# A change to a kernel

A Trainium2 kernel in raw Bass. Each change is traced through the code before it is run; then its result is given, and at the end why.

## The inputs

From the reference program:

~~~python
D_MODEL = 1024
BATCH = 1
SEQ = 256
DEPTH = 2
GMLP_GROUPS = 8
GMLP_GROUP_DIM = 64
GMLP_WIDTH = GMLP_GROUPS * GMLP_GROUP_DIM
CHUNK = 128
MLA_HEADS = 8
QK_NOPE_DIM = 64
QK_ROPE_DIM = 32
V_HEAD_DIM = 64
Q_LORA_RANK = 384
KV_LORA_RANK = 256
QK_HEAD_DIM = QK_NOPE_DIM + QK_ROPE_DIM
MLA_WIDTH = MLA_HEADS * V_HEAD_DIM
ROPE_THETA = 10000.0
Q_BLOCK = 128
IN_SPLITS = (
    GMLP_WIDTH,
    2 * GMLP_WIDTH,
    2 * GMLP_WIDTH + Q_LORA_RANK,
    2 * GMLP_WIDTH + Q_LORA_RANK + KV_LORA_RANK,
    2 * GMLP_WIDTH + Q_LORA_RANK + KV_LORA_RANK + QK_ROPE_DIM,
    2 * GMLP_WIDTH + Q_LORA_RANK + KV_LORA_RANK + QK_ROPE_DIM + D_MODEL,
)
IN_TOTAL = 2 * GMLP_WIDTH + Q_LORA_RANK + KV_LORA_RANK + QK_ROPE_DIM + 2 * D_MODEL
DENSE_FF = 2752
N_EXPERTS = 8
TOP_K = 2
EXPERT_FF = 3584
MOE_BLOCK = 128
N_DENSE = (DEPTH + 1) // 2
N_MOE = DEPTH // 2
EPS = 1e-6
kernel_name = "hybrid_gmlp_mla_moe_block"
_drawn_inputs = setup_inputs
def setup_inputs(seed: int = 0) -> dict:
    key = jax.random.key(seed)
    ks = iter(jax.random.split(key, 32))
    L, D = DEPTH, D_MODEL
    def nrm(shape, scale):
        return jax.random.normal(next(ks), shape, jnp.float32) * scale
    return {
        "x": nrm((BATCH, SEQ, D), 1.0),
        "c": nrm((BATCH, D), 1.0),
        "positions": jnp.broadcast_to(jnp.arange(SEQ, dtype=jnp.int32)[None, :], (BATCH, SEQ)),
        "ada_w": nrm((L, D, 6 * D), D ** -0.5),
        "ada_b": nrm((L, 6 * D), 0.02),
        "norm_mix_pre": 1.0 + nrm((L, D), 0.05),
        "norm_mix_post": 1.0 + nrm((L, D), 0.05),
        "norm_ffn_pre": 1.0 + nrm((L, D), 0.05),
        "norm_ffn_post": 1.0 + nrm((L, D), 0.05),
        "w_in": nrm((L, D, IN_TOTAL), D ** -0.5),
        "gmlp_ln_g": 1.0 + nrm((L, GMLP_WIDTH), 0.05),
        "gmlp_ln_b": nrm((L, GMLP_WIDTH), 0.02),
        "gmlp_ws": nrm((L, GMLP_GROUPS, CHUNK, CHUNK), CHUNK ** -0.5),
        "gmlp_bs": 1.0 + nrm((L, GMLP_GROUPS, CHUNK), 0.02),
        "mla_q_norm": 1.0 + nrm((L, Q_LORA_RANK), 0.05),
        "mla_w_uq": nrm((L, Q_LORA_RANK, MLA_HEADS * QK_HEAD_DIM), Q_LORA_RANK ** -0.5),
        "mla_kv_norm": 1.0 + nrm((L, KV_LORA_RANK), 0.05),
        "mla_w_ukv": nrm((L, KV_LORA_RANK, MLA_HEADS * (QK_NOPE_DIM + V_HEAD_DIM)), KV_LORA_RANK ** -0.5),
        "w_branch_a": nrm((L, GMLP_WIDTH, D), GMLP_WIDTH ** -0.5),
        "w_branch_b": nrm((L, MLA_WIDTH, D), MLA_WIDTH ** -0.5),
        "w_out": nrm((L, D, D), D ** -0.5),
        "ffn_w_gate": nrm((N_DENSE, D, DENSE_FF), D ** -0.5),
        "ffn_w_up": nrm((N_DENSE, D, DENSE_FF), D ** -0.5),
        "ffn_w_down": nrm((N_DENSE, DENSE_FF, D), DENSE_FF ** -0.5),
        "moe_router": nrm((N_MOE, D, N_EXPERTS), D ** -0.5),
        "moe_router_bias": nrm((N_MOE, N_EXPERTS), 0.01),
        "moe_w1": nrm((N_MOE, N_EXPERTS, D, EXPERT_FF), D ** -0.5),
        "moe_w3": nrm((N_MOE, N_EXPERTS, D, EXPERT_FF), D ** -0.5),
        "moe_w2": nrm((N_MOE, N_EXPERTS, EXPERT_FF, D), EXPERT_FF ** -0.5),
    }
def setup_inputs(seed=0):
    import zlib
    import numpy as np
    out = dict(_drawn_inputs(seed))
    spreads = {}
    factors = {'mla_q_norm': 5.888, 'gmlp_ln_b': 2.67}
    for name, (base, spread) in spreads.items():
        noise = np.random.default_rng([zlib.crc32(name.encode()), seed]).standard_normal(out[name].shape)
        drawn = base * np.exp(spread * noise) if base else spread * noise
        out[name] = __import__('jax').numpy.asarray(drawn.astype(out[name].dtype))
    for name, factor in factors.items():
        out[name] = (out[name] * factor).astype(out[name].dtype)
    return out
~~~

## The kernel

This version passes the check below. Parts that the changes do not touch are left out, as marked.

~~~python
from contextlib import ExitStack
import numpy as np
import concourse.bass as bass
from concourse import mybir
P = 128
D = 1024
SEQ = 256
T = SEQ // P
K = D // P
L = 2
GROUPS, GDIM = 8, 64
GW = GROUPS * GDIM
# ... lines 13 to 22 left out
FF_TILES = [(g, c) for g, w in enumerate(FF_SIZES) for c in range((w + P - 1) // P)]
# ... lines 24 to 28 left out
EXPERTS = 8
# ... lines 30 to 35 left out
NRAW, NHIGH, NLOW = 5, 5, 4
EXTRA = 2
# ... lines 38 to 45 left out
i32 = mybir.dt.int32
ALU = mybir.AluOpType
ACT = mybir.ActivationFunctionType
AX = mybir.AxisListType.X
# ... lines 50 to 63 left out
UNIT_AT = {u: i for i, u in enumerate(UNIT_ORDER)}
# ... lines 65 to 80 left out
def ffn_chunks():
    out = []
    for j, w in enumerate(FF_SIZES):
        at = FF_SIZES[:j].count(w)
        for kind in ("fg", "fu"):
# ... lines 86 to 90 left out
CHUNK = {name: s for s, (name, _, _, _) in enumerate(WEIGHTS)}
# ... lines 92 to 99 left out
def stream():
    out = [("first", 0, k) for k in range(K)]
    for s in range(PLAIN, NW):
        for a, (_, _, at) in enumerate(ADA_AT):
# ... lines 104 to 108 left out
RAW_OF = {(kind, n, q): r for r, (kind, n, q) in enumerate(STREAM)}
NR = len(STREAM)
def raw_ring():
    out, free, fills, last = [], list(range(NRAW)), [0] * (NRAW + EXTRA), [None] * (NRAW + EXTRA)
    for r in range(NR + ITEMS * PER_ITEM):
        c = r - NR
        if c == JOIN:
            free = list(range(NRAW, NRAW + EXTRA)) + free
        slot = free.pop(0)
        if not (slot >= NRAW and c >= LEAVE):
# ... lines 119 to 126 left out
RING = raw_ring()
LAST_IN = [max(r for r, (s, _, _) in enumerate(RING) if s == slot) for slot in range(NRAW + EXTRA)]
GATES = [(l, v) for l, v in ADA if v in (G_M, G_F)]
def spot(kind, g, half=1):
# ... lines 131 to 141 left out
    return out
LAST = [(PER_ITEM - 2 + h, "w2", NG - 1, h) for h in range(2)]
# ... lines 144 to 149 stand in the diff
    out, at = [], [0, 0]
    for n in range(UNITS_ALL):
        small = n in SMALL_AT
        item, g = divmod(at[small], NG)
        out.append((LARGE + item if small else item, g))
# ... lines 155 to 159 left out
END = LARGE - 1
SMALL = [i >= LARGE for i, _ in UNITS]
# ... lines 162 to 164 left out
PREP_OF = {i: p for p, i in enumerate(PREPS)}
# ... lines 166 to 170 left out
GATHERED = {i: sum((o >= LARGE) == (i >= LARGE) for o in PREPS[1:p + 1]) for p, i in enumerate(PREPS)}
FINISHED = {i: f + 1 for f, i in enumerate(FINISH)}
# ... lines 173 to 179 stand in the diff
    kin = [o for o in order[:j] if (o >= LARGE) == (i >= LARGE)]
    return kin[-1] if kin else None
# ... lines 182 to 200 left out
def build(nc, A, out):
    with ExitStack() as ctx:
        def sb(name, shape, dt=f32):
            return ctx.enter_context(nc.sbuf_tensor(name, shape, dt))
        def sem(name):
            return ctx.enter_context(nc.semaphore(name))
        raw = sb("raw", [P, NRAW, CH])
        hi = sb("hi", [P, NHIGH, CH], f32r)
        lo = sb("lo", [P, NLOW, CH], f32r)
        x = sb("x_tok", [P, T, D])
        r2 = sb("r2", [P, T * D])
        r3 = sb("r3", [P, T * D])
        r4 = sb("r4", [P, 4 * 512])
        r5 = sb("r5", [P, T * HEADS * VD])
        r6 = sb("r6", [P, 2 * HEADS * SEQ])
        r7 = sb("r7", [P, D])
        gate_m = sb("gate_m", [P, D])
        cbc = sb("c_rows", [P, D])
        hTh, hTl = (sb(n, [P, K, SEQ], f32r) for n in ("hT_hi", "hT_lo"))
        bTh, bTl = (sb(n, [P, K, SEQ], f32r) for n in ("bT_hi", "bT_lo"))
# ... lines 221 to 225 left out
        before = sb("before", [P, P])
# ... lines 227 to 241 left out
        pos_tab, gate_tab = (sb(n, [P, T, ITEMS]) for n in ("pos_tab", "gate_tab"))
        pg = sb("pg", [P, T])
# ... lines 244 to 253 stand in the diff
        msy, msx = (sb(n, [P, T, 2]) for n in ("mean_sq_y", "mean_sq_x"))
        ps = ctx.enter_context(nc.psum_tensor("ps", [P, 8, 512], f32))
# ... lines 256 to 258 left out
        scratch = r3[:, 0:T * D].rearrange("p (t d) -> p t d", t=T)
        scratch_m = r5[:, :].rearrange("p (c s) -> p c s", c=2)
        hf = r3[:, 0:K * SEQ].rearrange("p (k s) -> p k s", k=K)
        h0 = r2[:, 0:K * SEQ].rearrange("p (k s) -> p k s", k=K)
# ... lines 263 to 269 left out
        qT = r6[0:QKD, 0:HEADS * SEQ].rearrange("p (h s) -> p h s", h=HEADS)
        kT = r6[0:QKD, HEADS * SEQ:2 * HEADS * SEQ].rearrange("p (h s) -> p h s", h=HEADS)
        ln_g, ln_b = r6[:, HEADS * SEQ:HEADS * SEQ + GW], r6[:, HEADS * SEQ + GW:HEADS * SEQ + 2 * GW]
        o_tok = r6[:, 0:T * GW].rearrange("p (t d) -> p t d", t=T)
# ... lines 274 to 280 stand in the diff
        c_row = r7[0:1, :]
        x_scaled = r7[:, :].rearrange("p (t d) -> p t d", t=T)
        early = [r4[:, 320:320 + 2 * (QR + KVR + ROPE)], r3[:, 0:2 * GW], r6[:, 0:1344], r3[:, 1024:1024 + 2 * GW],
                 r6[:, 1344:2688], r5[:, 0:2 * GW], r6[:, 2688:4032], gate_m[:, 0:2 * GW]]
        diag = r4[:, 4 * 512 - T * P:].rearrange("p (t s) -> p t s", t=T)
        slots_i, eidx_i = r4[:, 0:P].bitcast(i32), r4[:, P:P + EXPERTS].bitcast(i32)
        tok_i = r4[:, P + EXPERTS:P + EXPERTS + T].bitcast(i32)
# ... lines 288 to 293 left out
        stack = r2[:, 1280:1280 + HALF_CAP]
        slots_s = r2[:, 1344:1344 + P]
        x_rows_of = {False: cbc, True: gate_m}
        x_staged = {False: r3[:, 0:K * P].rearrange("p (k s) -> p k s", k=K),
                    True: r3[:, 1536:1536 + K * HALF_CAP].rearrange("p (k s) -> p k s", k=K)}
        y_rows = {False: r5[:, :], True: gate_m[:, :]}
        def x_pair(i):
            if i >= LARGE:
                both = (bTh, bTl)[(i - LARGE) % 2]
                return both[:, :, P:P + HALF_CAP], both[:, :, P + HALF_CAP:2 * P]
            at = slice((i % 2) * P, (i % 2 + 1) * P)
            return hTh[:, :, at], hTl[:, :, at]
        def x_both(i):
            return (bTh, bTl)[(i - LARGE) % 2][:, :, P:2 * P]
        h_both = bTh[:, 4:8, 0:P]
        def large_slots(n):
            return slice(4, 8) if n == UNITS_ALL - 1 else slice(0, 4)
        def raw_of(r, e=CH):
            slot = RING[r][0]
            return raw[:, slot, 0:e] if slot < NRAW else r6[:, (slot - NRAW) * CH:(slot - NRAW) * CH + e]
# ... lines 314 to 321 left out
        def hslots(g):
            return slice(4 * (g % 2), 4 * (g % 2) + 4)
# ... lines 324 to 328 left out
        def col(at, n=1):
# ... lines 330 to 333 left out
        raw_full = [sem(f"raw_full{i}") for i in range(NRAW + EXTRA)]
# ... lines 335 to 340 left out
        raw_done = sem("raw_done")
# ... lines 342 to 369 left out
        first_hot, idx_full, idx_ready = sem("first_hot"), sem("idx_full"), sem("idx_ready")
        xr_full, xr_act, xr_dve = sem("xr_full"), sem("xr_act"), sem("xr_dve")
        bw_ready, bw_full, ov_ready, hot0_ready, x0_act = (sem(n) for n in ("bw_ready", "bw_full", "ov_ready", "hot0_ready", "x0_act"))
# ... lines 373 to 379 stand in the diff
        v_step, v_loop, v_rows = sem("v_step"), sem("v_loop"), sem("v_rows")
        p_step = sem("p_step")
        block = ctx.enter_context(nc.Block())
        @block.sync
        def _(sp):
            sp.dma_start(c_row, A["c"]).then_inc(c_in, 16)
            for t in range(T):
                sp.dma_start(x[:, t, :], A["x"][0, t * P:(t + 1) * P, :]).then_inc(x_in[t], 16)
            def slot_free(r):
                slot, fill, before_ = RING[r]
                if before_ is not None:
                    sp.wait_ge(raw_done, before_ + 1)
                elif slot == NRAW:
                    sp.wait_ge(rows_out, 16)
                elif slot == NRAW + 1:
                    sp.wait_ge(xn_out, 16)
            def early_load(s):
                _, t, (a, b), _ = WEIGHTS[s]
                sp.dma_start(early[s], A[t][a, b]).then_inc(early_in[s], 16)
            def first_pair(kk, arrived):
                for s in range(2):
                    _, t, (a, b), e = WEIGHTS[s]
                    at = slice(kk * e // 2, (kk + 1) * e // 2)
                    sp.dma_start(early[s][:, at], A[t][a, b][:, at]).then_inc(arrived[s], 16)
            for r, (kind, n, q) in enumerate(STREAM):
                slot_free(r)
                if kind == "first" and q < 2:
                    sp.dma_start(raw[:, q, 0:D], A["w_first"][q, :, 0:D]).then_inc(half_in[q], 16)
                    sp.dma_start(raw[:, q, D:CH], A["w_first"][q, :, D:CH]).then_inc(raw_full[q], 16)
                    if q == 0:
                        sp.dma_start(cols[:, :], A["cols"]).then_inc(consts_in, 16)
# ... lines 411 to 414 left out
                elif kind == "ada":
# ... lines 416 to 420 left out
                sp.dma_start(raw_of(r, e), src).then_inc(raw_full[RING[r][0]], 16)
                if kind == "first":
                    early_load(q)
            def moe_load(r, kind, e, g, half):
                slot_free(r)
                src = A["moe_" + kind]
                src = src[e, g, half] if isinstance(e, int) else \
                    src[bass.ds(e, 1), g, half, :, :].rearrange("e p n -> p (e n)")
                sp.dma_start(raw_of(r), src).then_inc(raw_full[RING[r][0]], 16)
# ... lines 430 to 438 left out
            for n, (i, g) in enumerate(UNITS):
                if g == 0 and i:
                    sp.wait_ge(experts_ready, 1)
                    expert[i] = sp.value_load(info[0:1, i:i + 1], min_val=0, max_val=EXPERTS - 1)
# ... lines 443 to 446 left out
            def store(n):
                for i, (t, half) in enumerate(((1, 0), (1, 1), (0, 0), (0, 1))):
                    sp.wait_ge(o_done, 4 * n + i + 1)
                    at = slice(half * 512, (half + 1) * 512)
                    sp.dma_start(out[0, t * P:(t + 1) * P, at], o_sb[:, t, at]).then_inc(out_done, 16)
                sp.wait_ge(out_done, 64 * (n + 1))
            sp.wait_ge(route_ready, 1)
            spare = sp.value_load(info[0:1, ITEMS:ITEMS + 1], min_val=0, max_val=SPARE)
            store(0)
            with sp.If(spare > 0):
                for i in range(EXPERTS, ITEMS):
                    with sp.If(spare > i - EXPERTS):
                        item_loads(i, sp.value_load(info[0:1, i:i + 1], min_val=0, max_val=EXPERTS - 1))
                store(1)
        @block.gpsimd
        def _(pool):
            def load_ws(l):
                pool.dma_start(r7[:, :], A["ws"][l]).then_inc(ws_in, 16)
            def load_ln(l):
                pool.dma_start(ln_g, A["ln_g"][l:l + 1].to_broadcast([P, GW])).then_inc(ln_in, 16)
                pool.dma_start(ln_b, A["ln_b"][l:l + 1].to_broadcast([P, GW])).then_inc(ln_in, 16)
            def spread_gate(g, dst, s):
# ... lines 469 to 471 left out
                pool.dma_start(dst[:, :], gate_rows[g:g + 1].rearrange("o p k -> o (p k)").to_broadcast([P, D])).then_inc(s, 16)
# ... lines 473 to 482 left out
            for j in range(SPARE):
                pool.memset(spare_no[:, j, :], float(j)).then_inc(p_step, 1)
            for f in range(HALF):
                value = float(np.float32(1.0) / np.float32(THETA) ** np.float32(2.0 * f / ROPE))
# ... lines 487 to 489 left out
            pool.iota(tok_i, pattern=[[P, T]], base=0, channel_multiplier=1).then_inc(p_step, 1)
            pool.memset(vals[:, :, :], 1.0).then_inc(p_step, 1)
# ... lines 492 to 510 left out
            C1 = 6.28125
            C2 = float(np.round((TWO_PI - C1) * 2 ** 20) / 2 ** 20)
            C3 = float(TWO_PI - C1 - C2)
# ... lines 514 to 521 stand in the diff
                m = pool.tensor_scalar(ang[:, t, :], inv[:, :], posf[:, t:t + 1], None, ALU.mult)
            link(m)
            for dst, quarter in ((cosT, 0.25), (sinT, 0.0)):
# ... lines 525 to 549 left out
            pool.wait_ge(z_full, 2 * T)
            spread_gate(3, gate_f, gate_f_in)
# ... lines 552 to 558 stand in the diff
            pool.tensor_copy(slots_s[:, HALF_CAP:P], slots[:, 0:HALF_CAP]).then_inc(small_ready, 1)
            pool.tensor_tensor(stack, ident[:, 0:HALF_CAP], ident[:, HALF_CAP:P], ALU.add).then_inc(small_ready, 1)
            pool.wait_ge(xn_out, 16)
            def gather_rows(i):
                p, before_ = PREP_OF[i], same_kind_before(PREPS[1:], i)
                pool.wait_ge(idx_ready, p + 1)
                if before_ is not None:
                    pool.wait_ge(m_gath, 2 * PREP_OF[before_] + 2)
                if i >= LARGE and PREP_OF[i] > 4:
                    pool.wait_ge(rows_out, ROWS_OUT[before_ - 1])
                rows_each = P if i < LARGE else HALF_CAP
                pool.indirect_dma_start(out=x_rows_of[i >= LARGE][0:rows_each, :], out_offset=None, in_=rows_x,
                                        in_offset=bass.IndirectOffsetOnAxis(ap=sidx[0:rows_each, i:i + 1], axis=0),
                                        bounds_check=SEQ - 1, oob_is_err=False).then_inc(rows_in[i >= LARGE], 16)
            def scatter_rows(i):
# ... lines 574 to 584 stand in the diff
                if n in FINISH_AT:
                    scatter_rows(FINISH_AT[n])
# ... lines 587 to 592 stand in the diff
            def hi_part(s):
                r = RAW_OF["w", s, 0]
# ... lines 595 to 627 left out
            def square_half(src, half, acc):
                act.activation(scratch_m[:, half, :], src, ACT.Square, scale=D ** -0.5, accum_out=acc[:, half:half + 1]).then_inc(sq_done, 1)
# ... lines 630 to 670 left out
            def h_first(k):
# ... lines 672 to 674 left out
                act.activation(h0[:, k, :], ps[:, X_FIRST[b], (k % 2) * SEQ:(k % 2 + 1) * SEQ], ACT.Identity,
# ... lines 676 to 685 left out
            def mixer(l):
# ... lines 687 to 713 left out
                for kk in range(LATC):
                    act.wait_ge(latT_full, 3 * l + kk // 2 + 1)
                    at = COL_QN + l * QC + kk if kk < QC else COL_KVN + l * KC + kk - QC
                    act.activation(bTh[:, kk, :], ps[:, [5, 6, 0][kk // 2], (kk % 2) * SEQ:(kk % 2 + 1) * SEQ],
# ... lines 718 to 745 left out
                def exps(u):
                    heads, keys = (4, P) if u < 2 else (2, SEQ)
# ... lines 748 to 758 left out
                def sigmoid(name):
# ... lines 760 to 764 left out
                    act.activation(S[:, at:at + 2, half * SEQ:(half + 1) * SEQ],
# ... lines 766 to 796 left out
            def ffn():
# ... lines 798 to 806 left out
                for j, w in enumerate(FF_SIZES):
# ... lines 808 to 834 left out
            for t in range(T):
                m = act.activation(xn[:, t, :], x[:, t, :], ACT.Identity, scale=rstd[:, T + t:T + t + 1])
# ... lines 837 to 863 left out
            def rows_hi(i, h):
# ... lines 865 to 869 left out
                act.activation(x_pair(i)[0][:, k, :], x_staged[i >= LARGE][:, k, :], ACT.Copy).then_inc(m_xh, 1)
# ... lines 871 to 876 left out
            def small_hi(n):
                act.wait_ge(m_sm, N_SMALL[n + 1])
                act.activation(h_both[:, :, 0:HALF_CAP], h_small, ACT.Copy).then_inc(m_hh, 1)
            def weighted_y(i):
                small, before_ = i >= LARGE, same_kind_before(FINISH, i)
                act.wait_ge(used, NW + unit_chunk(FINAL[i], "w2", 1) + 1)
                if before_ is not None:
                    act.wait_ge(rows_out, ROWS_OUT[before_])
# ... lines 885 to 887 left out
                act.activation(y_rows[small].rearrange("p (c s) -> p c s", c=2), ps[:, bank:bank + 2, :], ACT.Identity,
                               scale=held[:, i, 2:3]).then_inc(m_yc, 1)
            def up_done(n, kind):
                act.wait_ge(used, NW + unit_chunk(n, kind, 1) + 1)
            def unit(n):
# ... lines 893 to 914 left out
                if (i, g) == (END, 3):
                    act.wait_ge(m_gt, 1)
                    act.activation(r4[:, 512:512 + SEQ], ps[:, 3, 0:SEQ], ACT.Copy).then_inc(m_gtc, 1)
# ... lines 918 to 935 left out
            def spare_item(i):
# ... lines 937 to 943 left out
                for g in range(NG):
# ... lines 945 to 950 left out
                    if g == 3:
                        act.wait_ge(m_gt, i - (EXPERTS - 2))
                        act.activation(r4[:, 512:512 + SEQ], ps[:, 7, 0:SEQ], ACT.Copy).then_inc(m_gtc, 1)
# ... lines 954 to 957 left out
            def drain(i):
                if i < EXPERTS:
                    act.wait_ge(rows_out, ROWS_OUT[same_kind_before(FINISH + [END], END)])
# ... lines 961 to 964 left out
            def y_half(q):
                act.activation(scratch[:, q // 2, (q % 2) * 512:(q % 2 + 1) * 512], y_exp[:, q // 2, (q % 2) * 512:(q % 2 + 1) * 512],
                               ACT.Square, scale=D ** -0.5, accum_out=ms[:, q:q + 1]).then_inc(sq_done, 1)
# ... lines 968 to 993 left out
        def _(dve):
# ... lines 995 to 1000 left out
            def ada_quarter(a, q):
# ... lines 1002 to 1008 left out
                m.then_inc(raw_done, 1)
                dve.wait_ge(raw_done, r + 1)
# ... lines 1011 to 1034 left out
            def first_block(k):
# ... lines 1036 to 1043 left out
                first_sum(k, 1, sc).then_inc(raw_done, 1)
                dve.wait_ge(raw_done, RAW_OF["first", 0, k] + 1)
# ... lines 1046 to 1055 left out
            def lo_part(s):
# ... lines 1057 to 1060 left out
                dve.tensor_tensor(low_of(s, e), raw_of(r, e), high_of(s, e).bitcast(f32), ALU.subtract).then_inc(raw_done, 1)
# ... lines 1062 to 1077 left out
            def moe_lo(*chunks):
                for c in chunks:
# ... lines 1080 to 1082 left out
                    dve.tensor_tensor(low_of(s), raw_of(r), high_of(s).bitcast(f32), ALU.subtract).then_inc(raw_done, 1)
# ... lines 1084 to 1110 left out
            def mixed(n, t, last, gate):
# ... lines 1112 to 1115 left out
                for half in (1, 0):
                    if half == 0:
                        guard(msy[:, t, :])
                    at = slice(half * 512, (half + 1) * 512)
# ... lines 1120 to 1122 left out
            def residual_half(n, t, half):
                at = slice(half * 512, (half + 1) * 512)
# ... lines 1125 to 1131 left out
            def turned(t):
# ... lines 1133 to 1137 left out
                else:
                    for half in range(2):
                        at = slice(half * 512, (half + 1) * 512)
# ... lines 1141 to 1171 left out
            for t in range(T):
                dve.wait_ge(x_in[t], 16)
                dve.scalar_tensor_tensor(y_sb[:, t, :], x[:, t, :], 1.0 / D, x[:, t, :], ALU.mult, ALU.mult,
# ... lines 1175 to 1185 left out
            def mixer(l):
# ... lines 1187 to 1199 left out
                for kk in range(LATC):
                    dve.wait_ge(latTh_ready, LATC * l + min(kk - kk % 2 + 2, LATC))
                    at = COL_QN + l * QC + kk if kk < QC else COL_KVN + l * KC + kk - QC
                    dve.scalar_tensor_tensor(bTl[:, kk, :], ps[:, [5, 6, 0][kk // 2], (kk % 2) * SEQ:(kk % 2 + 1) * SEQ],
# ... lines 1204 to 1230 left out
                cb, sbc = (z[:, :, :].unsqueeze(2).to_broadcast(shape) for z in (cosT, sinT))
# ... lines 1232 to 1239 left out
                for t in range(T):
                    m = dve.tensor_copy(k_tok[:, t, :, NOPE:QKD],
                                        qk[:, t, HEADS, NOPE:QKD].unsqueeze(1).to_broadcast([P, HEADS, ROPE]))
# ... lines 1243 to 1254 left out
                def soft(u):
                    heads, keys = (4, P) if u < 2 else (2, SEQ)
# ... lines 1257 to 1261 left out
                    mb = mask[:, 2 * P - keys:2 * P].unsqueeze(1).to_broadcast([P, heads, keys])
                    dve.tensor_tensor(sv, ps[:, S_BANK[u], :].rearrange("p (h s) -> p h s", h=heads), mb, ALU.add).then_inc(s_ready, 1)
                    dve.wait_ge(s_ready, n)
                    link(dve.reduce_max(mx[:, u, 0:heads], sv, AX))
                    dve.tensor_scalar(nmx[:, u, 0:heads], mx[:, u, 0:heads], -(QKD ** -0.5), None, ALU.mult).then_inc(nmx_ready, 1)
                def scale_o(t):
# ... lines 1268 to 1274 left out
                    dve.tensor_tensor(o_tok[:, t, :].rearrange("p (h d) -> p h d", h=HEADS), ps[:, 2, :].rearrange("p (h d) -> p h d", h=HEADS),
                                      rinv[:, t, :].unsqueeze(2).to_broadcast([P, HEADS, VD]), ALU.mult).then_inc(o_ready, 1)
                def branch_lo(i):
                    t = i % T
                    dve.wait_ge(brTh_ready, 4 * l + i + 1)
                    dst = slice(4 * (i // T), 4 * (i // T) + 4), slice(t * P, (t + 1) * P)
# ... lines 1281 to 1298 left out
                for j in range(4):
# ... lines 1300 to 1304 left out
                    for m_ in range(2):
# ... lines 1306 to 1308 left out
                        dve.tensor_tensor(merged[:, mm, :], sg[:, 0:SEQ], sg[:, SEQ:2 * SEQ], ALU.add).then_inc(mg_done, 1)
# ... lines 1310 to 1313 left out
            def ffn():
                def hidden_rows_lo(j):
                    slots = 4 * (j % 2), (FF_SIZES[j] + P - 1) // P
                    for t in range(T):
                        dve.wait_ge(hbh_ready, T * j + t + 1)
                        at = slice(slots[0], slots[0] + slots[1]), slice(t * P, (t + 1) * P)
                        dve.tensor_tensor(bTl[:, at[0], at[1]], ps[:, FU_BANK[t], 0:slots[1] * P].rearrange("p (c s) -> p c s", c=slots[1]),
                                          bTh[:, at[0], at[1]].bitcast(f32), ALU.subtract).then_inc(hb_ready, 1)
                for j, w in enumerate(FF_SIZES):
# ... lines 1323 to 1337 left out
            E = EXPERTS
            at = [0]
            def tile(*shape):
                n = int(np.prod(shape))
                v = r4[:, 1024 + at[0]:1024 + at[0] + n]
                at[0] += n
                return v.rearrange("p (a b) -> p a b", a=shape[0]) if len(shape) == 2 else (
                    v.rearrange("p (a b c) -> p a b c", a=shape[0], b=shape[1]) if len(shape) == 3 else v)
            ex, sel, lg, rank = tile(T, E), tile(T, E), tile(T, E), tile(T, E)
# ... lines 1347 to 1349 left out
            cmp, eq = tile(T, E, E), tile(T, E, E)
            ov, orank, ee, one, which, w3 = tile(E), tile(E), tile(E, E), tile(SPARE, E), tile(SPARE, E), tile(T, SPARE, E)
# ... lines 1352 to 1357 stand in the diff
            dve.tensor_tensor(wra, wr, AB[:, 3, 0, :].unsqueeze(2).to_broadcast([P, K, E]), ALU.mult)
            dve.reduce_sum(bw, wrb.rearrange("p k e -> p e k"), AX).then_inc(bw_ready, 1)
            moe_lo(0, 1)
            def top_two(t):
                dve.wait_ge(router_full, t + 1)
                link(dve.scalar_tensor_tensor(lg[:, t, :], ps[:, R_BANK[t], 0:E], rstd[:, T + t:T + t + 1], base, ALU.mult, ALU.add))
                other = lg[:, t, :].unsqueeze(1).to_broadcast([P, E, E])
                own = lg[:, t, :].unsqueeze(2).to_broadcast([P, E, E])
# ... lines 1366 to 1369 left out
                link(dve.reduce_sum(rank[:, t, :], cmp[:, t], AX))
                dve.tensor_scalar(sel[:, t, :], rank[:, t, :], 1.5, None, ALU.is_lt).then_inc(sel_ready, 1)
# ... lines 1372 to 1400 left out
            link(dve.reduce_max(small[:, 0:T], lg, AX))
# ... lines 1402 to 1406 left out
            def gates():
                dve.wait_ge(ex_done, 1)
                link(dve.tensor_tensor(ex, ex, sel, ALU.mult))
                link(dve.reduce_sum(small[:, T:2 * T], ex, AX))
# ... lines 1411 to 1419 left out
            def expert_ranks():
                link(dve.tensor_scalar(orank, cnt, 0.0, None, ALU.add))
                link(dve.tensor_scalar(orank[:, 0:1], orank[:, 0:1], 4.0 * SEQ, None, ALU.add))
                other = orank.unsqueeze(1).to_broadcast([P, E, E])
                own = orank.unsqueeze(2).to_broadcast([P, E, E])
# ... lines 1425 to 1428 left out
                link(dve.reduce_sum(order, cmp[:, 0], AX))
            def expert_order():
                link(dve.tensor_tensor(perm, order.unsqueeze(1).to_broadcast([P, E, E]),
                                       eidx[:, :].unsqueeze(2).to_broadcast([P, E, E]), ALU.is_equal))
                link(dve.tensor_tensor(ee, perm, eidx[:, :].unsqueeze(1).to_broadcast([P, E, E]), ALU.mult))
                link(dve.reduce_sum(info_f[:, 0:E], ee, AX))
                dve.tensor_copy(info[:, 0:E], info_f[:, 0:E]).then_inc(experts_ready, 1)
# ... lines 1436 to 1446 stand in the diff
                link(dve.tensor_scalar(capx, order, LARGE - 0.5, float(HALF_CAP), ALU.is_lt, ALU.mult))
                link(dve.tensor_tensor(ov, cnt, capx, ALU.subtract))
                link(dve.tensor_scalar(ov, ov, HALF_CAP + 0.5, None, ALU.is_gt))
# ... lines 1450 to 1452 left out
            def spare_ranks():
                link(dve.reduce_sum(info_f[:, ITEMS:ITEMS + 1], ov, AX))
                link(dve.tensor_tensor(ee, lt_mask[:, :, :], ov.unsqueeze(1).to_broadcast([P, E, E]), ALU.mult))
                link(dve.reduce_sum(orank, ee, AX))
                link(dve.tensor_tensor(one, spare_no[:, :, :], orank.unsqueeze(1).to_broadcast([P, SPARE, E]), ALU.is_equal))
            def spare_experts():
                link(dve.tensor_tensor(one, one, ov.unsqueeze(1).to_broadcast([P, SPARE, E]), ALU.mult))
                link(dve.tensor_tensor(which, one, eidx[:, :].unsqueeze(1).to_broadcast([P, SPARE, E]), ALU.mult))
                dve.reduce_sum(info_f[:, E:ITEMS], which, AX)
                for t in range(T):
                    m = dve.scalar_tensor_tensor(w3[:, t], over[:, t, :].unsqueeze(1).to_broadcast([P, SPARE, E]), 1.0 - HALF_CAP,
                                                 one, ALU.add, ALU.mult)
                link(m)
            def spare_tables():
                link(dve.reduce_sum(pos_tab[:, :, E:ITEMS], w3, AX))
                link(dve.tensor_scalar(pos_tab[:, :, E:ITEMS], pos_tab[:, :, E:ITEMS], -1.0, None, ALU.add))
                for t in range(T):
                    m = dve.tensor_tensor(w3[:, t], gate_x[:, t, :].unsqueeze(1).to_broadcast([P, SPARE, E]), one, ALU.mult)
                link(m)
                link(dve.reduce_sum(gate_tab[:, :, E:ITEMS], w3, AX))
# ... lines 1473 to 1477 left out
            def gate_hot(t):
                return dve.tensor_scalar(r4[:, 256 + t * P:256 + (t + 1) * P], slots[:, :], pg[:, t:t + 1], vals[:, t, 2:3],
                                         ALU.is_equal, ALU.mult)
            def picked(i, p):
                dve.tensor_copy(pg[:, :], pos_tab[:, :, i:i + 1].rearrange("p t o -> p (t o)"))
                dve.tensor_copy(vals[:, :, 2], gate_tab[:, :, i:i + 1].rearrange("p t o -> p (t o)")).then_inc(v_loop, 1)
# ... lines 1484 to 1489 stand in the diff
                for t in range(T):
                    m = one_hot(t, 1.0, i >= LARGE)
# ... lines 1492 to 1500 left out
            def rows(i):
                p = PREP_OF[i]
                bank = 7 if p < 3 else 3
                dve.wait_ge(idx_full, p + 1)
                dve.tensor_copy(held[:, i, :], ps[:, bank, 0:4]).then_inc(v_rows, 1)
# ... lines 1506 to 1512 stand in the diff
                    k = 4 * h + kk
                    m = dve.tensor_scalar(r3[:, k * P:(k + 1) * P], ps[:, 6 if h else 7, kk * P:(kk + 1) * P],
# ... lines 1515 to 1520 left out
            def rows_lo(i, h):
                dve.wait_ge(m_xh, 2 * PREP_OF[i] + h - 1)
                k = slice(4 * h, 4 * h + 4)
                high, low = x_pair(i)
                dve.tensor_tensor(low[:, k, :], x_staged[i >= LARGE][:, k, :], high[:, k, :].bitcast(f32), ALU.subtract).then_inc(m_x, 1)
# ... lines 1526 to 1540 left out
            def small_lo(n):
                dve.wait_ge(m_hh, n + 1)
                dve.tensor_tensor(h_both[:, :, HALF_CAP:P], h_small, h_both[:, :, 0:HALF_CAP].bitcast(f32), ALU.subtract).then_inc(m_h, 1)
# ... lines 1544 to 1548 left out
            def spare_hidden_lo(i, g):
                dve.wait_ge(m_hh, i * NG + g + 1)
                dve.tensor_tensor(bTl[:, hslots(g), 0:P], ps[:, 6, :].rearrange("p (c s) -> p c s", c=4),
# ... lines 1552 to 1560 stand in the diff
            TABLES = {0: expert_ranks, 1: expert_order, 2: item_tables, 4: overflow, 5: spare_ranks, 6: spare_experts, 7: spare_tables}
            def first_x():
# ... lines 1563 to 1573 left out
                link(dve.tensor_copy(pg[:, :], slot_x[:, :, 0]))
                for t in range(T):
# ... lines 1576 to 1581 stand in the diff
                i, g = UNITS[n]
                b = max(6 * n - 2, 0)
# ... lines 1584 to 1602 left out
                elif not SMALL[n]:
# ... lines 1604 to 1643 left out
            def gated(t):
                return dve.tensor_tensor(y_sb[:, t, :], y_exp[:, t, :], gate_f[:, :], ALU.mult)
            def last_residual(t):
                for half in range(2):
                    at = slice(half * 512, (half + 1) * 512)
                    dve.scalar_tensor_tensor(o_sb[:, t, at], y_sb[:, t, at], rstd[:, t:t + 1], x[:, t, at],
                                             ALU.mult, ALU.add).then_inc(o_done, 1)
# ... lines 1651 to 1656 stand in the diff
            y_inverse(0)
            add_y(EXPERTS - 1, 3, DRAIN[3])
# ... lines 1659 to 1681 left out
        def _(pe):
# ... lines 1683 to 1686 left out
            def chunk(name):
                s = CHUNK[name]
                pe.wait_ge(raw_done, RAW_OF["w", s, 0] + 1)
# ... lines 1690 to 1706 left out
            def pair_turn(b):
# ... lines 1708 to 1712 left out
                for k in (2 * b, 2 * b + 1):
                    for t in range(T):
                        at = (k % 2) * SEQ + t * P
# ... lines 1716 to 1739 left out
            def token_part(name, l, h, t, first=False):
                width, banks = {"cq": (QR, CQ_BANK), "kr": (KVR + ROPE, KR_BANK), "v": (GW, V_BANK), "u": (GW, U_BANK)}[name]
                wh, wl = chunk(f"m{l}.{name}{h}")
                for kk in range(4):
# ... lines 1744 to 1746 left out
                    w = slice(kk * width, (kk + 1) * width)
# ... lines 1748 to 1768 left out
            def mixer(l):
# ... lines 1770 to 1794 left out
                for kk in range(LATC):
                    for t in range(T):
                        m = pe.transpose(ps[:, [5, 6, 0][kk // 2], (kk % 2) * SEQ + t * P:(kk % 2) * SEQ + (t + 1) * P],
# ... lines 1798 to 1807 left out
                for h in range(2):
                    wh, wl = chunk(f"m{l}.uq{h}")
                    for t in range(T):
                        for kk in range(QC):
                            w = slice(kk * QR, (kk + 1) * QR)
# ... lines 1813 to 1822 left out
                for half in range(2):
                    for t in range(T):
# ... lines 1825 to 1829 left out
                        for kk in range(KC):
                            w = slice(kk * D + half * 512, kk * D + (half + 1) * 512)
# ... lines 1832 to 1836 left out
                def turn_q(j):
                    for hh in range(2):
                        for t in range(T):
                            m = pe.transpose(ps[0:QKD, QT_BANK[j], hh * SEQ + t * P:hh * SEQ + (t + 1) * P],
                                             qk[:, t, 2 * j + hh, :], ident[:, :])
                    m.then_inc(qT_full, 1)
                def turn_k(j):
                    for hh in range(2):
                        for t in range(T):
                            m = pe.transpose(ps[0:QKD, KT_BANK[j], hh * SEQ + t * P:hh * SEQ + (t + 1) * P],
# ... lines 1847 to 1863 left out
                def scores(u):
                    t, heads = (0, range(4 * u, 4 * u + 4)) if u < 2 else (1, (2 * u - 4, 2 * u - 3))
                    keys = (t + 1) * P
                    for n, h in enumerate(heads):
# ... lines 1868 to 1892 left out
                def gate(name, m_):
                    wh, wl = chunk(f"m{l}.{name}")
                    for k in range(K):
                        w = slice(k * 2 * P + m_ * P, k * 2 * P + (m_ + 1) * P)
                        m = three(ps[:, GATE_BANK[name], m_ * SEQ:(m_ + 1) * SEQ], wh[:, w], wl[:, w], hTh[:, k, :], hTl[:, k, :],
# ... lines 1898 to 1900 left out
                def branch(j):
                    wh, wl = chunk(f"m{l}.ab{j}")
                    for m_ in range(2):
                        for k in range(K):
                            w = slice(k * 2 * P + m_ * P, k * 2 * P + (m_ + 1) * P)
# ... lines 1906 to 2091 left out
            def slot_rows(i):
# ... lines 2093 to 2095 left out
                else:
                    pe.wait_ge(m_pos, p + 1)
                    pe.wait_ge(idx_ready, p)
# ... lines 2099 to 2103 left out
            def turn_rows(i, h):
                p = PREP_OF[i]
                pe.wait_ge(rows_in[i >= LARGE], 16 * GATHERED[i])
# ... lines 2107 to 2111 left out
            def moe_part(c):
                r, s = NR + c, NW + c
                pe.wait_ge(raw_done, r + 1)
# ... lines 2115 to 2155 left out
            def unit_down(n, turn_next=False, last=False):
                i, g = UNITS[n]
                small = SMALL[n]
                if g == 0:
# ... lines 2160 to 2162 left out
                    elif small:
                        pe.wait_ge(idx_ready, 3)
# ... lines 2165 to 2351 left out
~~~

## The check

Each version is built for the chip and then run in the instruction-level simulator with its race detector on. The run must end, and the outputs must be finite and agree with the reference within bounds. A version can fail by a data race, a semaphore race, a deadlock, NaN or inf, wrong values, a read of memory that it has not written, or a refusal by the build. The simulator fills memory that was never written with NaN and refuses most reads of bytes that still belong to an earlier tile. The race detector takes semaphore waits and drains, with what follows from them, as order. Queue order serves between TensorE's matmuls and transposes, except in the row-tile case below; on another engine it does not order a compute instruction's write after an earlier compute instruction's read, whatever the distance. It also counts as data races, when nothing orders them, two engines on one PSUM bank and 32-partition quadrant, reads included; two matmuls from different row tiles of one tiling mode into one bank and quadrant; and two Pool instructions in which different Q7 cores both read or both write the same 16 partitions, the cores being counted from each operand's start partition. A wait on an engine's compute instruction covers its earlier compute instructions. Most reads of SBUF or PSUM bytes last written under another tensor's name are refused, padding included.

## Change 1, to the kernel above

~~~diff
--- before.py
+++ after.py
@@ -144,6 +144,7 @@
 DRAIN = (7, 0, 1, 2)
 LARGE = 5
 HALF_CAP = P // 2
+K_TOP = 2
 UNITS_ALL = EXPERTS * NG
 SMALL_AT = [7 + 9 * k // 4 for k in range((EXPERTS - LARGE) * NG)]
 def units():
@@ -173,7 +174,7 @@
 FINISH_AT = {FINAL[i] + 2: i for i in FINISH}
 ROWS_OUT = {}
 for _i in FINISH:
-    ROWS_OUT[_i] = max(ROWS_OUT.values(), default=16) + (32 if _i >= LARGE else 16)
+    ROWS_OUT[_i] = max(ROWS_OUT.values(), default=16 * K_TOP) + (32 if _i >= LARGE else 16)
 ALL_ROWS = max(ROWS_OUT.values())
 def same_kind_before(order, i):
     j = order.index(i)
@@ -244,10 +245,10 @@
         vals = sb("slot_vals", [P, T, 4])
         held = sb("slot_held", [P, EXPERTS, 4])
         dump, ndump = sb("dump_row", [P, 1]), sb("neg_dump_row", [P, 1])
-        sidx = sb("token_row", [P, EXPERTS], i32)
+        sidx, yidx = (sb(n, [P, EXPERTS], i32) for n in ("token_row", "choice_row"))
         srow = sb("scatter_row_f", [P, 1])
         rows_x = nc.dram_tensor("rows_x", [SEQ, D], f32, kind="Internal").ap()
-        rows_y = nc.dram_tensor("rows_y", [SEQ + P, D], f32, kind="Internal").ap()
+        rows_y = nc.dram_tensor("rows_y", [K_TOP * SEQ + P, D], f32, kind="Internal").ap()
         gate_rows = nc.dram_tensor("gate_rows", [len(GATES), P, K], f32, kind="Internal").ap()
         info = sb("info", [P, ITEMS + 1], i32)
         gv = sb("ada_gate", [P, len(GATES), K])
@@ -274,7 +275,7 @@
         merged = r6[:, HEADS * SEQ:2 * HEADS * SEQ].rearrange("p (k s) -> p k s", k=K)
         y_exp = r6[:, 0:T * D].rearrange("p (t d) -> p t d", t=T)
         xn = r6[:, T * D:2 * T * D].rearrange("p (t d) -> p t d", t=T)
-        o_sb = xn
+        o_sb = y_second = xn
         x_rows = cbc
         ws = r7[:, :].rearrange("p (g t) -> p g t", g=GROUPS)
         gate_f = r7
@@ -373,7 +374,7 @@
         x0_dve, x0_high, x0_low = sem("x0_dve"), sem("x0_high"), sem("x0_low")
         ym_done, xh_done, hf_dve, hbt_full, rs_ready = (sem(n) for n in ("ym_done", "xh_done", "hf_dve", "hbt_full", "rs_ready"))
         rows_in = {False: sem("rows_in_large"), True: sem("rows_in_small")}
-        rows_out, y_in = sem("rows_out"), sem("y_in")
+        rows_out, y_in, y_whole = sem("rows_out"), sem("y_in"), sem("y_whole")
         m_up, m_st, m_sm = sem("m_up"), sem("m_st"), sem("m_sm")
         small_ready, experts_ready = sem("small_ready"), sem("experts_ready")
         o_done, out_done = sem("o_done"), sem("out_done")
@@ -514,8 +515,8 @@
             BIG = 1.5 * 2.0 ** 23
             LIMIT = float(np.nextafter(np.float32(np.pi), np.float32(0)))
             pool.tensor_copy(vals[:, :, 0], tok_i)
-            pool.tensor_scalar(dump[:, :], tok_i[:, 0:1], float(SEQ), None, ALU.add)
-            pool.tensor_scalar(ndump[:, :], tok_i[:, 0:1], -1.0, -float(SEQ), ALU.mult, ALU.add)
+            pool.tensor_scalar(dump[:, :], tok_i[:, 0:1], float(K_TOP * SEQ), None, ALU.add)
+            pool.tensor_scalar(ndump[:, :], tok_i[:, 0:1], -1.0, -float(K_TOP * SEQ), ALU.mult, ALU.add)
             pool.wait_ge(consts_in, 16)
             link(pool.tensor_copy(posf[:, :], col(COL_AT, T).bitcast(i32)))
             for t in range(T):
@@ -552,7 +553,8 @@
             pool.wait_ge(mt_ready, 2 * T)
             pool.memset(r6[:, 0:T * D], 0.0).then_inc(y_zero, 1)
             pool.wait_ge(y_zero, 1)
-            pool.dma_start(rows_y[0:SEQ].rearrange("(t p) d -> p t d", p=P), y_exp).then_inc(rows_out, 16)
+            for c in range(K_TOP):
+                pool.dma_start(rows_y[c * SEQ:(c + 1) * SEQ].rearrange("(t p) d -> p t d", p=P), y_exp).then_inc(rows_out, 16)
             pool.wait_ge(xn_ready, 1)
             pool.dma_start(rows_x.rearrange("(t p) d -> p t d", p=P), xn).then_inc(xn_out, 16)
             pool.tensor_copy(slots_s[:, 0:HALF_CAP], slots[:, 0:HALF_CAP]).then_inc(small_ready, 1)
@@ -574,11 +576,14 @@
                 f = FINISHED[i]
                 pool.wait_ge(m_yc, f)
                 rows_each = P if i < LARGE else HALF_CAP
-                halves = [slice(at, at + rows_each) for at in range(0, P, rows_each)]
-                for h, at in enumerate(halves):
-                    pool.wait_ge(rows_out, ROWS_OUT[i] - 16 * (len(halves) - h))
-                    pool.indirect_dma_start(out=rows_y, out_offset=bass.IndirectOffsetOnAxis(ap=sidx[0:rows_each, i:i + 1], axis=0),
-                                            in_=y_rows[i >= LARGE][at, :], in_offset=None, compute_op=ALU.add).then_inc(rows_out, 16)
+                pool.wait_ge(rows_out, ROWS_OUT[i] - (16 if i < LARGE else 32))
+                pool.indirect_dma_start(out=rows_y, out_offset=bass.IndirectOffsetOnAxis(ap=yidx[0:rows_each, i:i + 1], axis=0),
+                                        in_=y_rows[i >= LARGE][0:rows_each, :], in_offset=None,
+                                        bounds_check=K_TOP * SEQ - 1, oob_is_err=False).then_inc(rows_out, 16)
+                if i >= LARGE:
+                    pool.wait_ge(rows_out, ROWS_OUT[i] - 16)
+                    pool.indirect_dma_start(out=rows_y, out_offset=bass.IndirectOffsetOnAxis(ap=yidx[0:HALF_CAP, i:i + 1], axis=0),
+                                            in_=y_rows[True][HALF_CAP:P, :], in_offset=None, compute_op=ALU.add).then_inc(rows_out, 16)
             for n in range(UNITS_ALL):
                 if n in ROWS_AT:
                     gather_rows(ROWS_AT[n])
@@ -587,6 +592,8 @@
             pool.wait_ge(rows_out, ALL_ROWS)
             pool.wait_ge(raw_done, LAST_IN[NRAW] + 1)
             pool.dma_start(y_exp, rows_y[0:SEQ].rearrange("(t p) d -> p t d", p=P)).then_inc(y_in, 16)
+            pool.wait_ge(raw_done, LAST_IN[NRAW + 1] + 1)
+            pool.dma_start(y_second, rows_y[SEQ:K_TOP * SEQ].rearrange("(t p) d -> p t d", p=P)).then_inc(y_in, 16)
         @block.scalar
         def _(act):
             done = [PLAIN]
@@ -1352,6 +1359,7 @@
             info_f = tile(ITEMS + 1)
             slot_x, gate_x, over = tile(T, E), tile(T, E), tile(T, E)
             cnt, order, capx, perm = tile(E), tile(E), tile(E), tile(E, E)
+            which_choice, choice_tab = tile(T, E, E), tile(T, E)
             wr = col(COL_WR, K * E).rearrange("p (k e) -> p k e", k=K)
             link(dve.tensor_tensor(wrb, wr, AB[:, 3, 1, :].unsqueeze(2).to_broadcast([P, K, E]), ALU.mult))
             dve.memset(r4[:, 1024 + 4 * T * E + 2 * K * E:1024 + 4 * T * E + 3 * K * E], 0.0)
@@ -1436,11 +1444,13 @@
                 dve.wait_ge(experts_ready, 1)
                 for t in range(T):
                     dve.tensor_tensor(cmp[:, t], perm, slot_x[:, t, :].unsqueeze(1).to_broadcast([P, E, E]), ALU.mult)
+                    dve.tensor_tensor(which_choice[:, t], perm, rank[:, t, :].unsqueeze(1).to_broadcast([P, E, E]), ALU.mult)
                     m = dve.tensor_tensor(eq[:, t], perm, gate_x[:, t, :].unsqueeze(1).to_broadcast([P, E, E]), ALU.mult)
                 link(m)
             def item_tables():
                 for t in range(T):
                     dve.reduce_sum(pos_tab[:, t, 0:E], cmp[:, t], AX)
+                    dve.reduce_sum(choice_tab[:, t, :], which_choice[:, t], AX)
                     m = dve.reduce_sum(gate_tab[:, t, 0:E], eq[:, t], AX)
                 link(m)
             def overflow():
@@ -1484,6 +1494,7 @@
                 dve.wait_ge(v_loop, p + 1)
             def select(i):
                 p = PREP_OF[i]
+                dve.tensor_scalar(vals[:, :, 3], choice_tab[:, :, i], float(SEQ), None, ALU.mult)
                 picked(i, p)
                 if i >= LARGE:
                     dve.wait_ge(small_ready, 3)
@@ -1506,7 +1517,8 @@
                 dve.wait_ge(v_rows, 2 * p + 1)
                 dve.scalar_tensor_tensor(srow[:, :], held[:, i, 1:2], ndump[:, :], held[:, i, 0:1], ALU.mult, ALU.add).then_inc(v_rows, 1)
                 dve.wait_ge(v_rows, 2 * p + 2)
-                dve.tensor_scalar(sidx[:, i:i + 1], srow[:, :], dump[:, :], None, ALU.add).then_inc(idx_ready, 1)
+                dve.tensor_scalar(sidx[:, i:i + 1], srow[:, :], dump[:, :], None, ALU.add)
+                dve.tensor_scalar(yidx[:, i:i + 1], srow[:, :], dump[:, :], held[:, i, 3:4], ALU.add, ALU.add).then_inc(idx_ready, 1)
             def spare_gathered(i, h):
                 dve.wait_ge(m_gath, i * 2 + h + 1)
                 for kk in range(4):
@@ -1552,9 +1564,7 @@
                                   bTh[:, hslots(g), 0:P].bitcast(f32), ALU.subtract).then_inc(m_h, 1)
             def add_y(i, q, bank=7):
                 ya = y_exp[:, q // 2, (q % 2) * 512:(q % 2 + 1) * 512]
-                if q == 0 and i < EXPERTS:
-                    dve.wait_ge(y_in, 16)
-                elif q == 0:
+                if q == 0 and i >= EXPERTS:
                     dve.wait_ge(m_acc, (i - (EXPERTS - 1)) * 4)
                 dve.wait_ge(m_sc, (i - (EXPERTS - 1)) * 4 + q + 1)
                 dve.tensor_tensor(ya, ya, ps[:, bank, :], ALU.add).then_inc(m_acc, 1)
@@ -1576,6 +1586,7 @@
                     m = one_hot(t, 1.0)
                 m.then_inc(first_hot, 1)
                 gates()
+                dve.tensor_scalar(vals[:, :, 3], rank[:, :, 0], float(SEQ), None, ALU.mult)
                 dve.tensor_copy(vals[:, :, 2], gate_x[:, :, 0]).then_inc(v_loop, 1)
                 dve.wait_ge(v_loop, 1)
             def unit(n):
@@ -1651,6 +1662,9 @@
             first_x()
             for n in range(UNITS_ALL):
                 unit(n)
+            dve.wait_ge(y_in, 16 * K_TOP)
+            dve.tensor_tensor(y_exp, y_exp, y_second, ALU.add).then_inc(y_whole, 1)
+            dve.wait_ge(y_whole, 1)
             dve.wait_ge(gate_f_in, 16 * L)
             for q in range(3):
                 add_y(EXPERTS - 1, q, DRAIN[q])
~~~

### Trace

1. The hunks in order:
   - Constant `K_TOP = 2`.
   - `ROWS_OUT` base rises from 16 to 32.
   - New SBUF tile `yidx`. DRAM `rows_y` grows from 384 to 640 rows.
   - Alias `y_second = xn`, which is `r6[:, 2048:4096]`.
   - New semaphore `y_whole`.
   - `dump`/`ndump` move from 256 to 512.
   - Two zeroing DMAs of `y_exp` replace one, each adding 16 to `rows_out`.
   - `scatter_rows`: a plain bounded write through `yidx`, then an accumulating write for the lower half of small items.
   - A second readback DMA into `y_second`, on `y_in`.
   - New r4 tiles `which_choice`, `choice_tab`, with their products and sums.
   - `vals[:, :, 3]` is written in `select` and `first_x`.
   - `yidx` is computed from `held[:, i, 3:4]`.
   - The `y_in` wait leaves `add_y`; the wait and an addition go before the drain.

2. `ROWS_OUT`. The first finished item gets 48 if large, 64 if small. Its first scatter waits for `ROWS_OUT[i]` minus 16 or 32, which is 32 either way. That equals both zero fills. A small item's second scatter waits for `ROWS_OUT[i] - 16`, the first scatter's completion. The accumulating write therefore cannot overlap the plain one. The pool side agrees with itself.

3. Index arithmetic. For a filled slot, `srow` = token − (512+p), so `srow + dump` = token and `yidx` = token + `held[...,3]`. With choice 1 and token 255 that is 511, exactly the bound. An empty slot has zero held values and gives 512+p, beyond 511, so the plain write skips it. The second small scatter has no bound and goes to 512..575, inside 640 rows. Nothing printed writes those dump rows before this add; the base kernel's dump rows 256 and up were also outside its zero fill, and accumulation reached them there too. They are never read back. The gather of `rows_x` is bounded at 255 and skips 512+p. The indices are sound.

4. Does each row of the two halves get one writer? A selected expert has `sel` true for rank below 1.5, so rank is 0 or 1 and a token's two experts hit rows t and 256+t. For `first_x`, `rank[:, :, 0]` is expert 0, matching `gate_x[:, :, 0]` beside it. An unselected rank up to 7 reaches `vals` but is not picked by the one-hot. Tokens that go to a spare item leave their row zero from the fill. The final sum of two halves is then the former sum.

5. Is `vals[:, :, 3]` ordered? In `select` it precedes `picked`, whose last copy increments `v_loop` and is waited on at p+1; a wait covers earlier instructions on that engine. Any guard against the PE's earlier read must already precede `select`, since `picked` wrote `vals[:, :, 2]` at that point with no wait of its own. `choice_tab` is written before the last reduce, which `link` takes. In `first_x` the write stands before the copy that increments `v_loop`. Closed.

6. `yidx` is read by the pool after `m_yc`, far beyond `idx_ready`, which is now on the `yidx` instruction. `sidx` is earlier on the same engine and is covered by that increment. The two scalars `dump` and `held` are both fp32 and so share a dtype, as the Trainium skill's VectorE page on scalar operands requires of two [P, 1] scalars in one instruction.

7. r4 room: the new tiles add 128 + 16 = 144 floats to a region of 1024. Lines 1347 to 1349 and `SPARE` are left out, so the total cannot be formed. The new tiles can lie in `diag`'s bytes (from 1792). The rank products come after `router_full`, so no late read of `diag` is visible.

8. Readback. `y_exp` is loaded after `rows_out` reaches `ALL_ROWS` and after slot NRAW's last reader. `y_second` waits for `LAST_IN[NRAW + 1] + 1`, the last reader of the upper half of r6. VectorE waits for `y_in` 32, the whole total of both DMAs. The addition is followed by a wait on `y_whole` before `add_y` reads. `o_sb` overwrites `y_second` only afterwards. These waits suffice.

9. Zero fill. Pool now issues `for c in range(K_TOP): pool.dma_start(rows_y[...], y_exp).then_inc(rows_out, 16)`, twice, with no wait between. Both read `r6[:, 0:2048]`. Who else relies on `rows_out`? `slot_free` in the SP block, which the diff does not touch: `elif slot == NRAW: sp.wait_ge(rows_out, 16)`. Formerly 16 was the full count of the single fill; now the full count is 32.

10. What follows that wait? At `c == JOIN` the ring prepends slots NRAW and NRAW+1. The first load into slot NRAW has `before_` None, so its guard is this wait. `raw_of` puts slot NRAW at `r6[:, 0:CH]`, which lies in the source of both fills.

11. Does something else order the second fill before that load? Its completion is signalled on `rows_out` alone. `xn_out` belongs to the following DMA on another semaphore, and SP waits for it only before the first load into slot NRAW+1, which comes after the first load into slot NRAW. The pool's own waits for 32 come later and do not reach SP before the first fill of slot NRAW in any printed line. The order is missing.

12. How is it met? With two DMAs on one semaphore, engine increments of either count toward 16. The same page warns that a wait can pass with the earlier transfer incomplete when two in flight share a semaphore. So the value 16 can be reached by different increments, and the second DMA's increments are unordered with SP's wait. That is a semaphore race at the wait itself. Directly behind it stands the data race: SP's weight load writes `r6[:, 0:CH]` while a fill may still read zeros there, so weights could also land in `rows_y`.

13. Ranking. The stale threshold is present on every schedule. The ambiguous wait is executed before the load that depends on it, so the semaphore fault is expected first, with the data race on r6 close behind. The other places close. The forecast is a failure at SP's `rows_out` wait, reported as a semaphore race.

Verdict before the run: it fails with a semaphore race (chance of passing: 5 in 100).

### Result

The version failed with a semaphore race.

~~~text
SemaphoreRace: SP (I-336) waits for semaphore $236 rows_out >= 16, which can be met by Pool (I-2079) (incremented it to 16) and also by Pool (I-2080) (incremented it to 32): on hardware the wait may pass after either.
~~~

## Trying a fix

Steps 9 to 12 found it: I-336 is SP's `sp.wait_ge(rows_out, 16)` in `slot_free`, and I-2079 and I-2080 are Pool's two fills. The repair must count both: `16 * K_TOP`. The other printed `rows_out` waits derive from `ROWS_OUT` or `ALL_ROWS`, already raised.

~~~diff
--- before.py
+++ after.py
@@ -392,5 +392,5 @@
                     sp.wait_ge(raw_done, before_ + 1)
                 elif slot == NRAW:
-                    sp.wait_ge(rows_out, 16)
+                    sp.wait_ge(rows_out, 16 * K_TOP)
                 elif slot == NRAW + 1:
                     sp.wait_ge(xn_out, 16)
~~~

At 32 both fills have finished reading `r6[:, 0:T * D]`, and the first scatter's increment follows Pool's own wait for 32, hence after the increments SP counts. No cycle is added, because neither fill depends on a load into slot `NRAW`. The risk is a fault hidden behind this one, in left-out guards around `vals` or in r4 reuse; the printed waits show none, so passing is likely. Chance of passing: 88 in 100.

The patched version passed the check.

The pass confirms that SP's wait for `16 * K_TOP` removes both the semaphore race and any data race on r6 behind it; the patched version was not run on a chip. The patch cures the fault and adds no more order than needed: the first load into slot `NRAW` waits for the second fill, which reads the same bytes. It gives up no part of the change, and no printed line shows another place to mend. The change's other hunks were not tested alone.

## Why change 1 failed

For a wait for at least a count of DMA increments, an increment that it did not count is safe only when ordered after the wait or after the increments that it counted. The second fill's increments were ordered after neither. Before the change there was one fill, and 16 was its full count. The Pool's later increments, the scatters, were held back by its own waits on that count.

On a chip the wait could pass while a fill still reads `y_exp`. SP's load into `r6[:, 0:CH]` could then put weights into `rows_y` instead of zeros. The plain scatters later overwrite the rows they name, so lasting damage is likely only in rows that no plain scatter names, such as those of tokens left to spare items, and likely those of item `END`, which `FINISH + [END]` keeps apart from `FINISH` (not run).

The trace in hindsight. Steps 9 to 12 decided it, and they hold. The data race of steps 12 and 13 was not reported, since the run stopped at the semaphore race; the patched version closes it by the same wait. Its pass also settles, for the simulator only, the doubts over the r4 room in step 7, where lines were left out, and the accumulation into dump rows in step 3. Step 5 leaned on an existing guard that the printed lines do not show.

To carry over. When one DMA on a semaphore becomes several, find every wait on that semaphore in all engine blocks, also those the diff leaves alone, and compare each threshold with the new full count.
